# A change to a kernel

A Trainium2 kernel in Tile. Each change is traced through the code before it is run; then its result is given, and at the end why.

## The inputs

From the reference program:

~~~python
D_MODEL = 2048
BATCH = 1
SEQ = 512
DEPTH = 1
HEAD_DIM = 128
MIX_WIDTH = D_MODEL
A_HEADS = MIX_WIDTH // (2 * HEAD_DIM)
B_HEADS = MIX_WIDTH // (2 * HEAD_DIM)
A_WIDTH = A_HEADS * HEAD_DIM
B_WIDTH = B_HEADS * HEAD_DIM
DIFF_DIM = HEAD_DIM // 2
IN_WIDTH = 3 * A_WIDTH + 3 * B_WIDTH
DILATED_CONFIGS = ((128, 1), (512, 4), (2048, 16))
ROPE_THETA = 500000.0
ROPE_FRACTION = 4
D_FF = ((-(-8 * D_MODEL // 3) + 255) // 256) * 256
Q_BLOCK = 128
RMS_EPS = 1e-6
SUBLN_EPS = 1e-5
NEG_INF = -1e30
kernel_name = 'hybrid_dilated_diff_attn_encoder_block'
_drawn_inputs = setup_inputs
def setup_inputs(seed: int = 0) -> dict:
    key = jax.random.key(seed)
    ks = jax.random.split(key, 11)
    f32 = jnp.float32
    def dense(k, shape):
        return jax.random.normal(k, shape, f32) * (shape[-2] ** -0.5)
    def gain(k, shape):
        return 1.0 + 0.02 * jax.random.normal(k, shape, f32)
    return {
        'x': jax.random.normal(ks[0], (BATCH, SEQ, D_MODEL), f32),
        'norm_attn': gain(ks[1], (DEPTH, D_MODEL)),
        'w_in': dense(ks[2], (DEPTH, D_MODEL, IN_WIDTH)),
        'lambda_qk': 0.1 * jax.random.normal(ks[3], (DEPTH, 4, DIFF_DIM), f32),
        'subln': gain(ks[4], (DEPTH, 2 * DIFF_DIM)),
        'w_out': dense(ks[5], (DEPTH, MIX_WIDTH, D_MODEL)),
        'norm_ffn': gain(ks[6], (DEPTH, D_MODEL)),
        'w_gate': dense(ks[7], (DEPTH, D_MODEL, D_FF)),
        'w_up': dense(ks[8], (DEPTH, D_MODEL, D_FF)),
        'w_down': dense(ks[9], (DEPTH, D_FF, D_MODEL)),
        'norm_final': gain(ks[10], (D_MODEL,)),
    }
def setup_inputs(seed=0):
    import zlib
    import numpy as np
    out = dict(_drawn_inputs(seed))
    spreads = {}
    factors = {'norm_attn': 2.67,
     'lambda_qk': 8.0,
     'subln': 5.097,
     'norm_ffn': 4.218,
     'norm_final': 2.864}
    for name, (base, spread) in spreads.items():
        noise = np.random.default_rng([zlib.crc32(name.encode()), seed]).standard_normal(out[name].shape)
        drawn = base * np.exp(spread * noise) if base else spread * noise
        out[name] = __import__('jax').numpy.asarray(drawn.astype(out[name].dtype))
    for name, factor in factors.items():
        out[name] = (out[name] * factor).astype(out[name].dtype)
    return out
~~~

## The kernel

This version passes the check below. Parts that the changes do not touch are left out, as marked.

~~~python
import math
from contextlib import ExitStack
import numpy as np
import concourse.bass as bass
import concourse.tile as tile
from concourse import mybir
from concourse._compat import with_exitstack
F32 = mybir.dt.float32
F32R = mybir.dt.float32r
I32 = mybir.dt.int32
AF = mybir.ActivationFunctionType
OP = mybir.AluOpType
AX = mybir.AxisListType
P = 128
S = 512
D = 2048
KT = D // P
NT = S // P
H = 8
HD = 128
FF = 5632
# ... lines 22 to 29 stand in the diff
LAM_INIT = 0.8 - 0.6 * math.exp(0.0)
MAGIC = 0x5F3759DF
SWAP_A = [(i + 16) % 32 for i in range(32)]
SWAP_B = [(i + 8) % 16 for i in range(16)] + list(range(16, 32))
A_STEPS = "r0,p0,r1,p1,,,s0,,s1,,s2,t0,s3,t1,,t2,o0,t3,,,o1"
B_LAST = "r0,p0,r1,p1,p2,,,s0,,s1,,s2,t0,s3,t1,,t2,o0,t3,,o1,,n0,,,,n1"
WARM = 10
B_STEPS = "r0,p0,r1,p1,p2,,,s0,,s1,,s2,t0,s3,t1,,t2,o0,t3,,,o1,,,n0,,,,,,n1"
@with_exitstack
def encoder_block(ctx: ExitStack, tc: tile.TileContext, io):
    nc = tc.nc
    pe, act, dve, pool = nc.tensor, nc.scalar, nc.vector, nc.gpsimd
    ctx.enter_context(tc.manual_schedule(engines={mybir.EngineType.PE}))
    def enter(name, bufs, **kw):
        return ctx.enter_context(tc.tile_pool(name=name, bufs=bufs, **kw))
    const = enter("const", 1)
    tiny = enter("tiny", 6)
    wst = enter("wst", 3)
    wsh = enter("wsh", 3)
    wsl = enter("wsl", 3)
    psum = enter("psum", 8, space=bass.MemoryType.PSUM)
    work = enter("work", 4, side="right")
    def stage(name, bufs, side="left"):
        return tc.alloc_tile_pool(name=name, bufs=bufs, side=side, reuse_waits="tile")
    bigx = stage("bigx", KT)
    half = stage("half", 16, "right")
    early = stage("early", 1, "right")
    biga = stage("biga", KT, "right")
    pools = {}
    def bank():
        return psum.tile([P, 512], F32, name="bank")
    def a_tile(dt=F32R):
        return biga.tile([P, 1024], dt, name="at")
    def x_tile(dt=F32R):
        return bigx.tile([P, 1024], dt, name="xt")
    def w_tile():
# ... lines 66 to 75 stand in the diff
    order += [io["w1"][0, 0, b] for b in range(4)]
    for h in range(2 * H):
        for b in range(2):
            order += [io["w1"][h // 2, 1 + h % 2, 2 * b + i] for i in range(2)]
            if h < 2 * H - 2:
# ... lines 81 to 90 stand in the diff
    def fetch():
# ... lines 92 to 98 stand in the diff
        for s in (slice(0, 256), slice(256, 1024)) if i == 0 else (slice(0, 1024),):
            nc.sync.dma_start(st[:, s], order[i][:, s])
            act.copy(hi[:, s], st[:, s])
            dve.tensor_sub(lo[:, s], st[:, s], hi[:, s].bitcast(F32))
            if s.stop == 256:
                load_x(0)
        ready.append((hi, lo))
# ... lines 106 to 112 stand in the diff
    ident = const.tile([P, P], F32, name="ident")
    ga = const.tile([P, KT], F32, name="ga")
    gf = const.tile([P, KT], F32, name="gf")
    xh = []
    def load_x(j):
        if j:
            st = a_tile(F32)
            nc.sync.dma_start(st, io["xT"][j])
        else:
            st = first_x
            nc.sync.dma_start(st[:, 512:], io["xT"][0][:, 512:])
        for i in range(2):
            k = 2 * j + i
            src = st[:, i * 512:(i + 1) * 512]
            t = x_tile()
            act.activation(t[:, :512], src, AF.Copy, scale=ga[:, k:k + 1])
            dve.scalar_tensor_tensor(t[:, 512:], src, ga[:, k:k + 1], t[:, :512].bitcast(F32),
                                     op0=OP.mult, op1=OP.subtract)
            xh.append(t)
    def rsqrt(v, n):
        nh = small(n)
        dve.tensor_scalar_mul(nh, v, -0.5)
        y = small(n)
        dve.tensor_scalar(y.bitcast(I32), v.bitcast(I32), 1, None, op0=OP.logical_shift_right)
        dve.tensor_scalar(y.bitcast(I32), y.bitcast(I32), -1, MAGIC, op0=OP.mult, op1=OP.add)
        for _ in range(3):
            t = small(n)
            if n == 1:
                dve.scalar_tensor_tensor(t, y, nh, y, op0=OP.mult, op1=OP.mult)
            else:
                dve.tensor_mul(t, y, y)
                dve.tensor_mul(t, t, nh)
            y2 = small(n)
            dve.scalar_tensor_tensor(y2, t, 1.5, y, op0=OP.add, op1=OP.mult)
            y = y2
        return y
    def spread(cols, n=NT):
        b = bank()
        for t in range(n):
            pe.transpose(b[:, t * P:(t + 1) * P], cols[:, t:t + 1].to_broadcast([P, P]), ident)
        return b
    def mm3(out, lh, ll, rh, rl, start, stop, **kw):
        pe.matmul(out, lh, rh, start=start, stop=False, **kw)
        pe.matmul(out, lh, rl, start=False, stop=False, **kw)
        pe.matmul(out, ll, rh, start=False, stop=stop, **kw)
    rstd = const.tile([P, NT], F32, name="rstd")
    tabs = {}
    def tables():
        rb = spread(rstd)
        for n in ("ca", "sa", "cb", "sb"):
            rows = 32 if n == "sa" else P
            t = early.tile([P, 512], F32, name=n)
            nc.sync.dma_start(t[:rows], io[n])
            dve.tensor_mul(t[:rows], t[:rows], rb[:rows])
            tabs[n] = t
    def first(b):
        nc.sync.dma_start(ident, io["ident"])
        ssq = const.tile([P, 2 * NT], F32, name="ssq")
        for t in range(NT):
            for j in range(2):
                xt = a_tile(F32)
                nc.sync.dma_start(xt, io["x"][t * P:(t + 1) * P, j * 1024:(j + 1) * 1024])
                act.activation(xt, xt, AF.Square, accum_out=ssq[:, 2 * t + j:2 * t + j + 1])
                yield
                yield
        v = small(NT)
        sv = ssq.rearrange("p (t j) -> p t j", j=2)
        dve.tensor_add(v, sv[:, :, 0], sv[:, :, 1])
        dve.tensor_scalar(v, v, 1.0 / D, EPS, op0=OP.mult, op1=OP.add)
        dve.tensor_copy(rstd, rsqrt(v, NT))
        keep_v(0, b)
        for _ in range(5):
            yield
        tables()
    def unit_v(p):
        b = [bank(), bank()]
        for kb in range(4):
            wh, wl = batch()
            for k4 in range(4):
                k = kb * 4 + k4
                if p == 0 and k % 2 == 0 and k < KT - 2:
                    load_x(k // 2 + 1)
                    if k == 0:
                        fetch()
                ws = slice(k4 * 256, (k4 + 1) * 256)
                for t in range(NT):
                    xs = slice(t * P, (t + 1) * P)
                    mm3(b[t // 2][:, (t % 2) * 256:(t % 2 + 1) * 256],
                        xh[k][:, xs], xh[k][:, 512 + t * P:512 + (t + 1) * P], wh[:, ws], wl[:, ws],
                        start=k == 0 and t % 2 == 0, stop=k == KT - 1, skip_group_check=True)
                yield
        if p == 0:
            side.append(first(b))
        else:
            keep_v(p, b)
    def keep_v(p, b):
        vh, vl = a_tile(), a_tile()
        for t in range(NT):
            src = b[t // 2][:, (t % 2) * 256:(t % 2 + 1) * 256]
            o = slice(t * 256, (t + 1) * 256)
            act.activation(vh[:, o], src, AF.Copy, scale=rstd[:, t:t + 1])
            dve.scalar_tensor_tensor(vl[:, o], src, rstd[:, t:t + 1], vh[:, o].bitcast(F32),
                                     op0=OP.mult, op1=OP.subtract)
        vpair[p] = (vh, vl)
    vpair = {}
    def rope(b, group):
        m, sw = w_tile(), w_tile()
# ... lines 220 to 225 left out
    def unit_qk(h):
        bq, bk = bank(), bank()
        for kb in range(4):
            wh, wl = batch()
            for k4 in range(4):
                k = kb * 4 + k4
                for j, b in enumerate((bq, bk)):
                    ws = slice(k4 * 256 + j * P, k4 * 256 + (j + 1) * P)
                    mm3(b, wh[:, ws], wl[:, ws], xh[k][:, :512], xh[k][:, 512:],
                        start=k == 0, stop=k == KT - 1)
                yield
        side.append((attend_a if h < H else attend_b)(h, bq, bk))
    def unit_head(h):
# ... lines 239 to 241 left out
        for i in range(KT):
            next(qk)
            yield
            if h < 2 * H - 2 and i % 8 == 7:
                for _ in range(4):
                    next(values_of[0])
                    yield
        for _ in qk:
            pass
        if h % 2 and h < 2 * H - 2:
            for _ in values_of[0]:
# ... lines 253 to 255 left out
    def transposed(pt, prob, qt):
        b = bank()
        for j in range(NT):
            pe.transpose(b[:, j * P:(j + 1) * P], prob[:, j * P:(j + 1) * P], ident)
        o = slice((qt % 2) * P, (qt % 2 + 1) * P)
        bv = b.rearrange("p (j q) -> p j q", j=NT)
        th = pt[0].rearrange("p (j q) -> p j q", j=NT)[:, :, o]
        tl = pt[1].rearrange("p (j q) -> p j q", j=NT)[:, :, o]
        act.copy(th, bv)
        dve.tensor_sub(tl, bv, th.bitcast(F32))
    def values(h, pt):
        vh, vl = vpair[h // 2]
        b = bank()
        for j in range(NT):
            vs = slice(j * 256 + (h % 2) * P, j * 256 + (h % 2 + 1) * P)
            ps = slice(j * 256, (j + 1) * 256)
            mm3(b[:, :256], vh[:, vs], vl[:, vs], pt[0][:, ps], pt[1][:, ps],
                start=j == 0, stop=j == NT - 1)
        return b
    def attend_a(h, *banks):
# ... lines 276 to 278 left out
        def parts(i):
            t = a_tile()
            act.copy(t[:, :512], mid[i])
            dve.tensor_sub(t[:, 512:], mid[i], t[:, :512].bitcast(F32))
            qk.append(t)
        def scores(qt):
            q, k = qk
            b = bank()
            qs = slice(qt * P, (qt + 1) * P)
            mm3(b, q[:, qs], q[:, 512 + qt * P:512 + (qt + 1) * P], k[:, :512], k[:, 512:],
                start=True, stop=True)
            e = w_tile()
            nmx, den, r = small(1), small(1), small(1)
            o = (NT - 1 - qt) * P
            dve.tensor_tensor_reduce(e, b, bias[:, o:o + 512], -1.0, 3.0e38, OP.add, OP.min, nmx)
            act.activation(e, e, AF.Exp, bias=nmx, scale=-1.0, accum_out=den)
# ... lines 295 to 301 left out
        def out(i):
            b = values(h, pts[i])
            act.copy(mixes[h][:, i * 256:(i + 1) * 256], b[:, :256])
        mixes[h] = h_tile()
        for step in A_STEPS.split(","):
            for a in step.split():
                {"r": turned, "p": parts, "s": scores, "t": turn, "o": out}[a[0]](int(a[1]))
            yield
        done.add(h)
    def attend_b(h, *banks):
        prob, pts, qk, mid = {}, {}, [], {}
        lo, hi = slice(0, 64), slice(64, 128)
        c0, c1 = slice(0, 512), slice(512, 1024)
        def turned(i):
            mid[i] = rope(banks[i], "b")
        def parts(i):
            if i == 0:
                m, q = mid[0], a_tile()
                act.copy(q[lo, c0], m[lo])
                act.copy(q[hi, c1], m[hi])
                dve.tensor_sub(q[hi, c0], m[lo], q[lo, c0].bitcast(F32))
                dve.tensor_sub(q[lo, c1], m[hi], q[hi, c1].bitcast(F32))
                qk.append(q)
            elif i == 1:
                m, kh = mid[1], a_tile()
                act.copy(kh[lo, c0], m[lo])
                act.copy(kh[hi, c1], m[hi])
                act.copy(kh[hi, c0], m[lo])
                act.copy(kh[lo, c1], m[hi])
                qk.append(kh)
            else:
                m, kh, kl = mid[1], qk[1], a_tile()
                dve.tensor_sub(kl[lo, c0], m[lo], kh[lo, c0].bitcast(F32))
                dve.tensor_sub(kl[hi, c1], m[hi], kh[hi, c1].bitcast(F32))
                act.copy(kl[hi, c0], kl[lo, c0].bitcast(F32))
                act.copy(kl[lo, c1], kl[hi, c1].bitcast(F32))
                qk.append(kl)
        def scores(qt):
# ... lines 340 to 342 left out
            for c in range(2):
                b = bank()
                qs = slice(c * 512 + qt * P, c * 512 + (qt + 1) * P)
                cs = slice(c * 512, (c + 1) * 512)
                pe.matmul(b, q[:, qs], kh[:, cs], start=True, stop=False)
                pe.matmul(b, q[:, qs], kl[:, cs], start=False, stop=True)
                dve.tensor_reduce(nmx[:, c:c + 1], b, axis=AX.X, op=OP.max, negate=True)
# ... lines 350 to 352 left out
            dve.scalar_tensor_tensor(r, r, nlam, dens[:, qt:qt + 1], op0=OP.mult, op1=OP.mult)
            dve.scalar_tensor_tensor(e[:, :512], e[:, 512:], r, e[:, :512], op0=OP.mult, op1=OP.add)
# ... lines 355 to 359 left out
        def out(i):
            b = values(h, pts[i])
            o = slice(i * 256, (i + 1) * 256)
            act.copy(mixes[h][:, o], b[:, :256])
            act.activation(sq[:, o], b[:, :256], AF.Square)
        def norm(i):
            if i == 0:
                b = bank()
                for t in range(NT):
                    pe.matmul(b[:, t:t + 1], sq[:, t * P:(t + 1) * P], ones, start=t == 0, stop=t == NT - 1,
                              skip_group_check=True)
                u, v = small(NT), small(NT)
                dve.scalar_tensor_tensor(u, dens[:, :NT], SUB_EPS, dens[:, :NT], op0=OP.mult, op1=OP.mult)
                dve.scalar_tensor_tensor(v, b[:, :NT], 1.0 / HD, u, op0=OP.mult, op1=OP.add)
                prob["r"] = rsqrt(v, NT)
            else:
                b = spread(prob["r"])
                dve.scalar_tensor_tensor(mixes[h], mixes[h], gsub, b, op0=OP.mult, op1=OP.mult)
        mixes[h] = h_tile()
        sq = w_tile()
        dens = tiny.tile([P, 2 * NT], F32, name="dens")
        for step in (B_STEPS if h < 2 * H - 1 else B_LAST).split(","):
            for a in step.split():
                {"r": turned, "p": parts, "s": scores, "t": turn, "o": out, "n": norm}[a[0]](int(a[1]))
            yield
        done.add(h)
    rest = {}
    ssq2 = const.tile([P, 16], F32, name="ssq2")
    x1t = {}
    def unit_out(c):
        xr = []
        b = [bank() for _ in range(NT)]
# ... lines 392 to 401 stand in the diff
                    nc.sync.dma_start(piece, io["x"][t * P:(t + 1) * P, c * 512:(c + 1) * 512])
                    xr.append(piece)
            for k2 in range(2):
                k = kb * 2 + k2
                if c == 0:
                    while k not in done:
                        advance()
                    m = mix_tile(k)
                    act.copy(m[:, :512], mixes[k])
                    dve.tensor_sub(m[:, 512:], mixes[k], m[:, :512].bitcast(F32))
                    mixes[k] = m
                m = mixes[k]
                ws = slice(k2 * 512, (k2 + 1) * 512)
                for t in range(NT):
                    mm3(b[t], m[:, t * P:(t + 1) * P], m[:, 512 + t * P:512 + (t + 1) * P], wh[:, ws], wl[:, ws],
                        start=k == 0, stop=k == KT - 1)
                yield
        if c == 0:
# ... lines 420 to 428 stand in the diff
            rest[t, c] = y
        side.append(turn_x(c))
    def place(i, dt=F32):
        return pools["mx"].tile([P, 1024], dt, name=f"m{i}")
    def mix_tile(k):
        if k < 10:
            return place(k, F32R)
        j, i = divmod(k - 10, 3)
        if i == 0:
            mix_tile.last = pools["mx"].tile([P, 7, 512], F32R, name=f"w{j}")
        return mix_tile.last[:, 2 * i:2 * i + 2].rearrange("p a q -> p (a q)")
# ... lines 440 to 446 stand in the diff
    x1_kept = tc.dram_tile((NT, 4, P, 512), F32, name="x1_kept")
    acts_kept = tc.dram_tile((NF, P, 512), F32, name="acts_kept")
    r2 = const.tile([P, NT], F32, name="r2")
    def turn_x(c):
        for _ in range(3 if c < 3 else 1):
            yield
        for i in range(2 * c, 2 * c + 2):
            raw = pools["mk"].tile([P, 1024], F32, name="raw").rearrange("p (a q) -> p a q", a=4)
            sums = pools["mk"].tile([P, 1024], F32, name="sums").rearrange("p (a q) -> p a q", a=4)
            for j in range(2):
                k = 2 * i + j
                q = k % 4
                b = bank()
                for n, t in enumerate((2, 3, 0, 1) if j == 0 else range(NT)):
                    pe.transpose(b[:, n * P:(n + 1) * P], rest[t, c][:, q * P:(q + 1) * P], ident)
                act.activation(raw[:, 2 * j:2 * j + 2].rearrange("p a q -> p (a q)"), b, AF.Copy,
                               scale=gf[:, k:k + 1])
                yield
            at = (pools["xa"], f"cp{i}") if i < 6 else (pools["mx"], f"w{i - 6}")
            cp = at[0].tile([P, 7, 512], F32R, name=at[1])
            dve.tensor_sub(sums[:, 0::2], raw[:, 1::2], raw[:, 0:1].to_broadcast([P, 2, 256]))
            dve.scalar_tensor_tensor(sums[:, 1], sums[:, 0], -1.0, raw[:, 3], op0=OP.mult, op1=OP.subtract)
            dve.scalar_tensor_tensor(sums[:, 3], sums[:, 1], -1.0, raw[:, 2], op0=OP.mult, op1=OP.subtract)
            for o, src in ((slice(0, 3), raw[:, 1:4]), (slice(3, 7), sums)):
                act.copy(cp[:, o, :256], src)
                dve.tensor_sub(cp[:, o, 256:], src, cp[:, o, :256].bitcast(F32))
            x1t[i] = cp
            yield
        if c == 3:
            v = small(NT)
            dve.tensor_reduce(v, ssq2.rearrange("p (t c) -> p t c", t=NT), axis=AX.X, op=OP.add)
            dve.tensor_scalar(v, v, 1.0 / D, EPS, op0=OP.mult, op1=OP.add)
            dve.tensor_copy(r2, rsqrt(v, NT))
            yield
# ... lines 481 to 567 stand in the diff
                if i:
                    yield
# ... lines 570 to 646 stand in the diff
    so_far = {}
    def finish(t, g):
        y = rest[t, g]
        jk = w_tile()
        col = ssq3[:, t * 4 + g:t * 4 + g + 1]
        act.activation(jk, y, AF.Square, accum_out=col)
        dve.tensor_mul(y, y, gfin[g // 2][:, (g % 2) * 512:(g % 2 + 1) * 512])
        v = small(1)
        dve.scalar_tensor_tensor(v, col, 1.0 / D, so_far.get(t, epsc), op0=OP.mult, op1=OP.add)
        so_far[t] = v
        if g == 3:
            r = rsqrt(v, 1)
            for c in range(4):
                if c % 2:
                    act.activation(rest[t, c], rest[t, c], AF.Copy, scale=r)
                else:
                    dve.tensor_scalar_mul(rest[t, c], rest[t, c], r)
                nc.sync.dma_start(io["out"][t * P:(t + 1) * P, c * 512:(c + 1) * 512], rest[t, c])
    side = []
    def advance():
        for g in list(side):
            try:
                next(g)
            except StopIteration:
                side.remove(g)
    def drive(unit, rate=1):
        for _ in unit:
            for _ in range(rate):
                advance()
    warm = w_tile().bitcast(mybir.dt.bfloat16)[:, :512]
    dve.memset(warm, 0.0)
    wb = bank()
    for i in range(WARM):
        pe.matmul(wb, warm[:, :P], warm, start=i == 0, stop=i == WARM - 1)
    epsc = const.tile([P, 1], F32, name="epsc")
    dve.memset(epsc, EPS)
    act.activation(small(1), epsc, AF.Exp)
    first_x = a_tile(F32)
    nc.sync.dma_start(first_x[:, :512], io["xT"][0][:, :512])
    nc.sync.dma_start(ga, io["ga"])
    drive(unit_v(0))
    bias = early.tile([P, 896], F32, name="bias")
    nc.sync.dma_start(bias, io["bias"])
    nc.sync.dma_start(gf, io["gf"])
    gsub = const.tile([P, 1], F32, name="gsub")
    nc.sync.dma_start(gsub, io["subln"])
    dve.tensor_scalar_mul(gsub, gsub, 1.0 - LAM_INIT)
    ones = const.tile([P, 1], F32, name="ones")
    dve.memset(ones, 1.0)
    lam = w_tile()[:, :4 * 64]
    nc.sync.dma_start(lam, io["lambda_qk"].to_broadcast([P, 256]))
    dots = const.tile([P, 2], F32, name="dots")
    for i in range(2):
        dve.tensor_mul(lam[:, i * 128:i * 128 + 64], lam[:, i * 128:i * 128 + 64], lam[:, i * 128 + 64:i * 128 + 128])
        dve.tensor_reduce(dots[:, i:i + 1], lam[:, i * 128:i * 128 + 64], axis=AX.X, op=OP.add)
    act.activation(dots, dots, AF.Exp)
    nlam = const.tile([P, 1], F32, name="nlam")
    dve.tensor_sub(nlam, dots[:, 1:2], dots[:, 0:1])
    dve.tensor_scalar_add(nlam, nlam, -LAM_INIT)
    for h in range(2 * H):
        drive(unit_head(h))
    bigx.release()
    pools["mx"] = stage("mx", 1)
    for c in range(4):
# ... lines 711 to 727 stand in the diff
    x = f["x"][0]
    a = {"x": x, "xT": np.ascontiguousarray(x.T.reshape(8, 2, P, S).transpose(0, 2, 1, 3)).reshape(8, P, 1024)}
    a["ga"] = np.ascontiguousarray(f["norm_attn"][0].reshape(KT, P).T)
    a["gf"] = np.ascontiguousarray(f["norm_ffn"][0].reshape(KT, P).T)
    a["subln"] = f["subln"].reshape(P, 1)
    a["gfin"] = f["norm_final"].reshape(1, D)
    a["lambda_qk"] = f["lambda_qk"].reshape(1, 256)
    w = f["w_in"][0].reshape(4, 4, P, 2, 3, 4, 2, HD)
    w1 = np.empty((2, 4, 3, 4, P, 4, 2, HD), np.float32)
    w1[:, :, 0] = w[:, :, :, :, 2].transpose(3, 4, 0, 2, 1, 5, 6)
    for h in range(2):
        w1[:, :, 1 + h] = w[:, :, :, :, :2, :, h].transpose(3, 5, 0, 2, 1, 4, 6)
    a["w1"] = w1.reshape(H, 3, 4, P, 1024)
    a["w2"] = np.ascontiguousarray(
        f["w_out"][0].reshape(8, 2, P, 4, 512).transpose(3, 0, 2, 1, 4)).reshape(4, 8, P, 1024)
    pair = lambda w, j: w.reshape(NP, 2, P, NF, P)[:, j].transpose(2, 1, 0, 3).reshape(NF, P, 1024)
# ... lines 744 to 750 stand in the diff
        c, s = np.cos(ang.astype(np.float64)), np.sin(ang.astype(np.float64))
        cc = np.concatenate([c, c, np.ones((dim - rot, S))]) * dim ** -0.25
        ss = np.concatenate([-s, s, np.zeros((dim - rot, S))]) * dim ** -0.25
        return cc.astype(np.float32), ss.astype(np.float32)
    ca, sa = rope(32, 128)
    cb, sb = rope(16, 64)
    a["ca"], a["sa"] = ca, np.ascontiguousarray(sa[:32])
    a["cb"], a["sb"] = np.concatenate([cb, cb]), np.concatenate([sb, sb])
    dist = np.abs(np.arange(896)[None, :] - 384 - np.arange(P)[:, None])
    count = (dist <= 64).astype(np.float64)
    count += (dist <= 256) & (dist % 4 == 0)
    count += (dist <= 1024) & (dist % 16 == 0)
    a["bias"] = np.where(count > 0, np.log(np.maximum(count, 1)), -1e30).astype(np.float32)
    a["ident"] = np.eye(P, dtype=np.float32)
    return a
def _build(arrays):
    import concourse.bacc as bacc
    nc = bacc.Bacc("TRN2", target_bir_lowering=False, num_devices=1, dynamic_dma_scratch_size=1024)
    io = {n: nc.dram_tensor(n, a.shape, mybir.dt.from_np(a.dtype), kind="ExternalInput").ap()
          for n, a in arrays.items()}
    io["out"] = nc.dram_tensor("out", (S, D), F32, kind="ExternalOutput").ap()
    with tile.TileContext(nc) as tc:
        encoder_block(tc, io)
    return nc
def kernel(**inputs):
    from concourse.bass_utils import run_bass_kernel_spmd as run
    arrays = _layout({k: np.asarray(v) for k, v in inputs.items()})
    nc = _build(arrays)
    r = run(nc, [arrays], core_ids=[0])
    return r.results[0]["out"].reshape(1, S, D)
~~~

## The check

Each version is built for the chip and then run in the instruction-level simulator with its race detector on. The run must end, and the outputs must be finite and agree with the reference within bounds. A version can fail by a data race, a semaphore race, a deadlock, NaN or inf, wrong values, a read of memory that it has not written, or a refusal by the build. The simulator fills memory that was never written with NaN and refuses most reads of bytes that still belong to an earlier tile. Tile gives a tile its slot at its first write; tiles of one tag take their slots in the order in which the code first writes them, while other ready work may be reordered; a deadlock over slots is found when the kernel is built.

## Change 1, to the kernel above

~~~diff
--- before.py
+++ after.py
@@ -22,8 +22,9 @@
 NF = FF // P
 CF = 4
 NCH = NF // CF
-HC = (NCH - 1) // 2
 NP = KT // 2
+CHUNKS = [range(1 + 4 * c, min(5 + 4 * c, 20)) for c in range(5)]
+DN = 4
 LAST_OUT = 4 * 8 + 2 * H * 6 - 1
 EPS = 1e-6
 SUB_EPS = 1e-5
@@ -66,10 +67,8 @@
         return work.tile([P, 512], F32, name="wk")
     def h_tile():
         return half.tile([P, 512], F32, name="hf")
-    def y_tile():
-        return pools["ys"].tile([P, 512], F32, name="y")
-    def c_tile():
-        return pools["acts"].tile([P, 1024], F32R, name="ac")
+    def y_tile(dt=F32):
+        return pools["ys"].tile([P, 1024], dt, name="y")
     def small(n):
         return tiny.tile([P, n], F32, name=f"sm{n}")
     order = []
@@ -81,10 +80,8 @@
                 order.append(io["w1"][h // 2 + 1, 0, 2 * (h % 2) + b])
     for c in range(4):
         order += [io["w2"][c, b] for b in range(8)]
-    for p in range(2):
-        for g in range(4):
-            order += [io["w4"][c, g, b] for c in range(p * HC, (p + 1) * HC) for b in range(2)]
-    order += [io["w4"][NCH - 1, g, b] for g in range(4) for b in range(2)]
+    order += [io["w4"][0, g, 0] for g in range(4)]
+    order += [io["w4"][1, g, b] for g in range(4) for b in range(2)]
     ready = []
     state = {"next": 0}
     AHEAD = 1
@@ -92,7 +89,7 @@
         i = len(ready)
         st = wst.tile([P, 1024], F32, name="st")
         if i >= len(order) - 8:
-            hi, lo = c_tile(), c_tile()
+            hi, lo = last_pair(i - len(order) + 8)
         else:
             hi = wsh.tile([P, 1024], F32R, name="hi")
             lo = wsl.tile([P, 1024], F32R, name="lo")
@@ -106,7 +103,7 @@
     def batch():
         i = state["next"]
         state["next"] += 1
-        last = LAST_OUT if i <= LAST_OUT else len(order) - 1
+        last = next(n for n in (LAST_OUT, len(order) - 9, len(order) - 1) if i <= n)
         while len(ready) <= min(i + (AHEAD if i else 0), last):
             fetch()
         return ready[i]
@@ -392,10 +389,10 @@
         for kb in range(8):
             wh, wl = batch()
             if c == 3 and kb == 4:
-                load_gu(0)
+                load_unit(0)
             if c == 3 and kb == 7:
                 for n in PRODUCTS[:2]:
-                    make_gu(0, n)
+                    make(0, n)
             if kb == 6:
                 for t in range(NT):
                     piece = w_tile()
@@ -420,9 +417,11 @@
             after_attention()
         if c == 3:
             for n in PRODUCTS[2:4]:
-                make_gu(0, n)
+                make(0, n)
         for t in range(NT):
-            y = y_tile()
+            if t % 2 == 0:
+                pair = y_tile()
+            y = pair[:, (t % 2) * 512:(t % 2 + 1) * 512]
             dve.tensor_add(y, b[t], xr[t])
             act.activation(xr[t], y, AF.Square, accum_out=ssq2[:, t * 4 + c:t * 4 + c + 1])
             act.dma_start(x1_kept[t, c], y)
@@ -440,7 +439,7 @@
     def after_attention():
         for p in (biga, early, half):
             p.release()
-        pools["ys"] = stage("ys", 5, "right")
+        pools["ys"] = stage("ys", 3, "right")
         pools["mk"] = stage("mk", 1, "right")
         pools["xa"] = stage("xa", 1, "right")
         pools["rb2"] = pools["mk"].tile([P, 512], F32, name="rb2")
@@ -481,87 +480,110 @@
             yield
             b = spread(r2)
             dve.tensor_copy(pools["rb2"], b)
-    acts = {}
-    PRODUCTS = ("11", "s2", "s3", "s1", "12", "22", "s4")
+    PRODUCTS = ("11", "s3", "s2", "12", "s1", "22", "s4")
     OPERAND = {"11": 0, "12": 1, "s4": 2, "s1": 3, "s2": 4, "s3": 5, "22": 6}
-    made, raws, ring = [], {}, [0]
-    at = [0]
-    def load_gu(f):
-        w = {}
-        for j, n in enumerate(("11", "22", "21", "12")):
-            if n == "21":
-                w[n] = wst.tile([P, 1024], F32, name="st")
+    UNITS = [("gu", f) for f in range(NF)] + [("dn", c, u) for c in range(len(CHUNKS)) for u in range(DN)]
+    made, raws, ring, at, limit = [], {}, [0], [0], [NF * 7]
+    combos = tc.dram_tile((NF // 2, P, 7, 512), F32, name="combos")
+    def width(i):
+        return 1024 if UNITS[i][0] == "gu" else 256 * len(CHUNKS[UNITS[i][1]])
+    def load_unit(i):
+        w, n = {}, width(i)
+        src = io["w3"][UNITS[i][1]] if UNITS[i][0] == "gu" else io["w5"][UNITS[i][2], UNITS[i][1]]
+        for name, j in (("11", 0), ("21", 2), ("22", 1), ("12", 3)):
+            if name == "21":
+                w[name] = wst.tile([P, 1024], F32, name="st")[:, :n]
             else:
-                w[n] = place(at[0] % 6)
+                w[name] = place(at[0] % 6)[:, :n]
                 at[0] += 1
-            nc.sync.dma_start(w[n], io["w3"][f, j])
-        raws[f] = w
-    def make_gu(f, n):
-        if n == "11":
-            if f + 1 < NF:
-                load_gu(f + 1)
-        w = raws[f]
-        if n == "s2":
-            w["s3"] = wst.tile([P, 1024], F32, name="st")
+            nc.sync.dma_start(w[name], src[j][:, :n])
+        raws[i] = w
+    def make(i, name):
+        n = width(i)
+        if i not in raws:
+            load_unit(i)
+        w = raws[i]
+        if name == "s3":
+            w["s3"] = wst.tile([P, 1024], F32, name="st")[:, :n]
             dve.tensor_add(w["s3"], w["11"], w["21"])
+        elif name == "s2":
             w["s1"] = w["21"]
             dve.tensor_add(w["s1"], w["21"], w["22"])
             w["s2"] = w["11"]
             dve.tensor_add(w["s2"], w["s1"], w["11"])
-        elif n == "s4":
+        elif name == "12" and i + 1 < len(UNITS) and (i + 1) * 7 < limit[0]:
+            load_unit(i + 1)
+        elif name == "s4":
             w["s4"] = w["s2"]
             dve.tensor_add(w["s4"], w["s2"], w["12"])
-        i = ring[0]
+        j = ring[0]
         ring[0] += 1
-        j = i % 5
-        hi = place(6 + j, F32R) if j < 2 else wsh.tile([P, 1024], F32R, name="hi")
-        lo = place(8 + j, F32R) if j < 2 else wsl.tile([P, 1024], F32R, name="lo")
-        act.copy(hi, w[n])
-        dve.tensor_sub(lo, w[n], hi.bitcast(F32))
+        if i < NF - 1:
+            j = j % 5 if j % 5 < 2 else None
+        else:
+            j = None if j % 4 else 0
+        hi = wsh.tile([P, 1024], F32R, name="hi") if j is None else place(6 + j, F32R)
+        lo = wsl.tile([P, 1024], F32R, name="lo") if j is None else place(8 + j, F32R)
+        act.copy(hi[:, :n], w[name])
+        dve.tensor_sub(lo[:, :n], w[name], hi[:, :n].bitcast(F32))
         made.append((hi, lo))
-    def made_gu(f, i):
-        while len(made) <= min(f * 7 + i + (3 if f or i else 0), NF * 7 - 1):
-            make_gu(*divmod_gu(len(made)))
-        return made[f * 7 + i]
-    def divmod_gu(j):
-        return j // 7, PRODUCTS[j % 7]
+    def make_to(k):
+        while len(made) <= min(k, limit[0] - 1):
+            make(len(made) // 7, PRODUCTS[len(made) % 7])
+    def product_of(i, j, ahead=3):
+        make_to(i * 7 + j + ahead)
+        return made[i * 7 + j]
+    def split(dst, src):
+        act.copy(dst[:, :, :256], src)
+        dve.tensor_sub(dst[:, :, 256:], src, dst[:, :, :256].bitcast(F32))
+    four = {}
     def unit_gu(f):
-        al, be, gm, de = bank(), bank(), bank(), bank()
-        into = {"11": al, "s2": be, "s3": gm, "s1": de, "12": al, "22": gm, "s4": de}
-        left, right = slice(0, 256), slice(256, 512)
-        u2, t = w_tile(), w_tile()
-        both = pools["mk"].tile([P, 1024], F32, name=("raw", "sums")[f % 2]).rearrange("p (h n q) -> p h n q", h=2, n=2)
-        g, up = y_tile(), y_tile()
+        apart = f == 0
+        al, be, gm = bank(), bank(), bank()
+        de = bank() if apart else al
+        into = {"11": al, "s3": gm, "s2": de, "12": be, "s1": de, "22": gm, "s4": de}
+        first, second = slice(0, 256), slice(256, 512)
+        a, b, g = w_tile(), w_tile(), w_tile()
+        s1, u2, q7, c11 = a[:, first], a[:, second], b[:, first], b[:, second]
+        if f % 2 == 0:
+            four["raw"] = pools["mk"].tile([P, 1024], F32, name="raw").rearrange("p (a q) -> p a q", a=4)
+        raw = four["raw"]
+        out = (raw[:, 1], raw[:, 0]) if f % 2 == 0 else (raw[:, 2], raw[:, 3])
         def product(i, pairs):
             n = PRODUCTS[i]
-            wh, wl = made_gu(f, i)
-            o = into[n]
+            wh, wl = product_of(f, i, 3 - i if len(pairs) == 6 else 3)
+            o = into[n][:, first]
             for p in pairs:
                 x = x1t[p][:, OPERAND[n]]
                 ws = slice(p * P, (p + 1) * P)
-                pe.matmul(o, wh[:, ws], x, start=p == 0 and i < 4, stop=False, skip_group_check=True)
-                pe.matmul(o[:, left], wl[:, ws], x[:, left], start=False, stop=p == NP - 1, skip_group_check=True)
+                mm3(o, wh[:, ws], wl[:, ws], x[:, :256], x[:, 256:],
+                    start=p == 0 and n in ("11", "s3", "12") + ("s2",) * apart,
+                    stop=p == NP - 1, skip_group_check=True)
         def after(i):
             if i == 0:
-                act.copy(u2, al)
+                act.copy(s1, al[:, first])
             elif i == 1:
-                dve.tensor_add(u2, be, u2)
+                act.copy(q7, gm[:, first])
+            elif i == 2 and apart:
+                dve.tensor_add(u2, de[:, first], s1)
+                dve.tensor_add(q7, q7, s1)
             elif i == 2:
-                dve.tensor_add(t, gm, u2)
+                act.copy(u2, al[:, first])
             elif i == 3:
-                dve.tensor_add(both[:, 1].rearrange("p n q -> p (n q)"), de, t)
+                dve.tensor_add(c11, be[:, first], s1)
             elif i == 4:
-                act.copy(up[:, left], al[:, right])
-                dve.tensor_add(up[:, left], al[:, left], up[:, left])
+                dve.tensor_add(g[:, second], de[:, first], q7)
             elif i == 5:
-                dve.tensor_add(both[:, 0].rearrange("p n q -> p (n q)"), gm, u2)
-                dve.tensor_add(g.rearrange("p (h q) -> p h q", h=2), both[:, :, 0], both[:, :, 1])
+                dve.tensor_add(g[:, first], gm[:, first], u2)
                 dve.tensor_mul(g, g, pools["rb2"])
                 act.activation(g, g, AF.Silu, scale=-1.0)
-            elif i == 6:
-                dve.tensor_add(t, de, u2)
-                dve.tensor_add(up[:, right], t[:, left], t[:, right])
-        if f == 0:
+                dve.tensor_mul(out[0], c11, g[:, first])
+            elif apart:
+                dve.tensor_add(s1, de[:, first], s1)
+                dve.tensor_mul(out[1], s1, g[:, second])
+            else:
+                dve.tensor_mul(out[1], al[:, first], g[:, second])
+        if apart:
             for i in range(4):
                 product(i, range(6))
                 yield
@@ -570,77 +592,186 @@
                     yield
             while side:
                 advance()
-            for i in range(4):
-                product(i, range(6, 8))
-                after(i)
-                yield
-        else:
-            for i in range(4):
-                product(i, range(8))
-                after(i)
-                yield
-        for i in range(4, 7):
-            product(i, range(8))
+        for i in range(7):
+            product(i, range(6, 8) if apart and i < 4 else range(8))
             after(i)
             if f == NF - 1 and i == 4:
-                for n in range(2):
-                    act_tile(n)
-                    fetch()
+                act_tile(0, place(7, F32R))
+                act_tile(1, place(9, F32R))
+                fetch()
             yield
-        dve.tensor_mul(g, g, up)
-        nc.sync.dma_start(acts_kept[f], g)
-    def act_tile(f):
+        if f // 2 in CHUNKS_ALL:
+            if f % 2:
+                keep_combos(f // 2, raw)
+        else:
+            for h in range(2):
+                nc.sync.dma_start(acts_kept[f][:, h * 256:(h + 1) * 256], out[h])
+    CHUNKS_ALL = [p for c in CHUNKS for p in c]
+    def keep_combos(i, raw):
+        sums = pools["mk"].tile([P, 1024], F32, name="sums").rearrange("p (a q) -> p a q", a=4)
+        dve.tensor_sub(sums[:, 0::2], raw[:, 1::2], raw[:, 0:1].to_broadcast([P, 2, 256]))
+        dve.scalar_tensor_tensor(sums[:, 1], sums[:, 0], -1.0, raw[:, 3], op0=OP.mult, op1=OP.subtract)
+        dve.scalar_tensor_tensor(sums[:, 3], sums[:, 1], -1.0, raw[:, 2], op0=OP.mult, op1=OP.subtract)
+        for o, src in ((0, raw[:, 1:3]), (2, raw[:, 3:4]), (3, sums[:, 0:2]), (5, sums[:, 2:4])):
+            n = src.shape[1]
+            y = y_tile(F32R).rearrange("p (n q) -> p n q", n=2)[:, :n]
+            split(y, src)
+            nc.sync.dma_start(combos[i][:, o:o + n], y.bitcast(F32))
+    acts, acc, ops = {}, {}, {}
+    nr2 = const.tile([P, NT], F32, name="nr2")
+    def act_tile(f, a=None):
         if f not in acts:
-            src = y_tile()
+            src = wst.tile([P, 1024], F32, name="st")[:, :512]
             nc.sync.dma_start(src, acts_kept[f])
-            a = pools["mk"].tile([P, 1024], F32R, name=("raw", "sums")[f]) if f < 2 else c_tile()
             act.copy(a[:, :512], src)
             dve.tensor_sub(a[:, 512:], src, a[:, :512].bitcast(F32))
             acts[f] = a
         return acts[f]
-    def load_rest():
-        for t in range(NT):
-            for c in range(4):
-                y = pools["rest"].tile([P, 512], F32, name=f"rest{t}{c}")
-                nc.sync.dma_start(y, x1_kept[t, c])
-                rest[t, c] = y
+    def places_for_acc():
+        for l in range(2):
+            acc[0, l] = y_tile()
+        acc[1, 0] = y_tile()
+        acc[1, 1] = pools["mk"].tile([P, 1024], F32, name="sums")
+        acc[2, 0] = pools["mk"].tile([P, 1024], F32, name="raw")
+        w = pools["mx"].tile([P, 7, 512], F32, name="w1")
+        for j, k in enumerate(((2, 1), (3, 0), (3, 1))):
+            acc[k] = w[:, 2 * j:2 * j + 2].rearrange("p a q -> p (a q)")
+    def load_operands(c, some=slice(None)):
+        for i in CHUNKS[c][some]:
+            n = (i - 1) % 7
+            t = (pools["xa"], f"cp{n}") if n < 6 else (pools["mx"], "w0")
+            ops[i] = t[0].tile([P, 7, 512], F32R, name=t[1])
+            pool.dma_start(ops[i].bitcast(F32), combos[i])
+    def unit_first():
+        places_for_acc()
+        load_operands(0)
+        dve.tensor_scalar_mul(nr2, r2, -1.0)
+        for u in range(DN):
+            wh, wl = batch()
+            if u == 3:
+                limit[0] = len(UNITS) * 7
+                make_to(NF * 7 + 2)
+            b = [bank() for _ in range(NT)]
+            for f in range(2):
+                ws = slice(f * 512, (f + 1) * 512)
+                for t in range(NT):
+                    mm3(b[t], acts[f][:, t * P:(t + 1) * P], acts[f][:, 512 + t * P:512 + (t + 1) * P],
+                        wh[:, ws], wl[:, ws], start=f == 0, stop=f == 1)
+                yield
+            for t in range(NT):
+                o = acc[u, t // 2][:, (t % 2) * 512:(t % 2 + 1) * 512]
+                act.copy(o[:, :256], b[t][:, :256])
+                act.activation(o[:, 256:], b[t][:, 256:], AF.Copy, scale=-1.0)
+    def unit_dn(c, u):
+        pairs = CHUNKS[c]
+        apart = c > 0 and u == 0
+        if u == 0 and c > 0:
+            load_operands(c, slice(3, None))
+        if u == 1 and c + 1 < len(CHUNKS):
+            load_operands(c + 1, slice(0, 3))
+        i0 = NF + c * DN + u
+        al, be, gm = bank(), bank(), bank()
+        de = bank() if apart else al
+        into = {"11": al, "s3": gm, "s2": de, "12": be, "s1": de, "22": gm, "s4": de}
+        s1, u2 = w_tile(), w_tile()
+        r = {(h, l): acc[u, l - 1].rearrange("p (t h q) -> p t h q", t=2, h=2)[:, :, h - 1]
+             for h in (1, 2) for l in (1, 2)}
+        def flat(x):
+            return x.rearrange("p (t q) -> p t q", t=2)
+        def add(h, l, x):
+            dve.tensor_add(r[h, l], flat(x), r[h, l])
+        def product(i, some):
+            n = PRODUCTS[i]
+            wh, wl = product_of(i0, i, 3 - i if some is early else 3)
+            for p in some:
+                x = ops[p][:, OPERAND[n]]
+                ws = slice((p - pairs[0]) * 256, (p - pairs[0] + 1) * 256)
+                for t in range(2):
+                    mm3(into[n][:, t * 256:(t + 1) * 256], x[:, t * P:(t + 1) * P],
+                        x[:, 256 + t * P:256 + (t + 1) * P], wh[:, ws], wl[:, ws],
+                        start=p == pairs[0] and t == 0 and n in ("11", "s3", "12") + ("s2",) * apart,
+                        stop=p == pairs[-1], skip_group_check=True)
+        def after(i):
+            if i == 0:
+                act.copy(s1, al)
+            elif i == 1:
+                add(2, 2, gm)
+            elif i == 2 and apart:
+                dve.tensor_add(u2, de, s1)
+                add(2, 2, s1)
+                add(1, 2, s1)
+            elif i == 2:
+                act.copy(u2, al)
+            elif i == 3:
+                add(1, 1, be)
+                add(1, 1, s1)
+            elif i == 4:
+                add(2, 2, de)
+                add(2, 1, u2)
+            elif i == 5:
+                add(2, 1, gm)
+            else:
+                add(1, 2, de)
+        early = pairs[:3]
+        if apart:
+            for i in range(4):
+                product(i, early)
+                yield
+        for i in range(7):
+            product(i, pairs[3:] if apart and i < 4 else pairs)
+            after(i)
+            if i0 == len(UNITS) - 1 and i == 3:
+                prepare_last()
+            yield
+        if c == len(CHUNKS) - 1:
+            for t in range(2):
+                add_x1(t, u)
+    def add_x1(t, u):
+        x1 = w_tile()
+        nc.sync.dma_start(x1, x1_kept[t, u])
+        y = rest[t, u] = acc[u, t // 2][:, (t % 2) * 512:(t % 2 + 1) * 512]
+        for h, r in enumerate((r2, nr2)):
+            s = slice(h * 256, (h + 1) * 256)
+            dve.scalar_tensor_tensor(y[:, s], y[:, s], r[:, t:t + 1], x1[:, s], op0=OP.mult, op1=OP.add)
+    late = []
+    def late_tile():
+        n = len(late)
+        if n % 3 == 0:
+            late_tile.last = pools["xa"].tile([P, 7, 512], F32R, name=f"cp{(0, 1, 5, 2, 3)[n // 3]}")
+        late.append(late_tile.last[:, 2 * (n % 3):2 * (n % 3) + 2].rearrange("p a q -> p (a q)"))
+        return late[-1]
+    def last_pair(i):
+        if 2 <= i < 5:
+            return wsh.tile([P, 1024], F32R, name="hi"), wsl.tile([P, 1024], F32R, name="lo")
+        return late_tile(), late_tile()
+    def prepare_last():
+        for f in range(NF - CF, NF):
+            act_tile(f, late_tile())
+        load_gfin()
+        fetch()
+        fetch()
     def to_rest(t, g, b):
         dve.scalar_tensor_tensor(rest[t, g], b, r2[:, t:t + 1], rest[t, g], op0=OP.mult, op1=OP.add)
-    def unit_dn(p, g):
-        b = [bank() for _ in range(NT)]
-        fs = range(p * HC * CF, (p + 1) * HC * CF)
-        for f in fs:
-            if f % 2 == 0:
-                w = batch()
-            if g == 0:
-                act_tile(min(f + 1, fs[-1]))
-            elif g == 3:
-                act_tile(min(fs[-1] + 1 + (f - fs[0]) // 5, NF - 1))
-            a = act_tile(f)
-            ws = slice((f % 2) * 512, (f % 2 + 1) * 512)
-            for t in range(NT):
-                mm3(b[t], a[:, t * P:(t + 1) * P], a[:, 512 + t * P:512 + (t + 1) * P],
-                    w[0][:, ws], w[1][:, ws], start=f == fs[0], stop=f == fs[-1])
-            yield
-        for t in range(NT):
-            to_rest(t, g, b[t])
     def unit_last():
         w = [batch() for _ in range(8)]
         for t in range(NT):
             for g in range(4):
                 b = bank()
                 for f in range(CF):
-                    a, (wh, wl) = act_tile((NCH - 1) * CF + f), w[g * 2 + f // 2]
+                    a, (wh, wl) = acts[NF - CF + f], w[g * 2 + f // 2]
                     ws = slice((f % 2) * 512, (f % 2 + 1) * 512)
                     mm3(b, a[:, t * P:(t + 1) * P], a[:, 512 + t * P:512 + (t + 1) * P],
                         wh[:, ws], wl[:, ws], start=f == 0, stop=f == CF - 1)
                 yield
+                if t < 2:
+                    add_x1(2 + t, g)
                 to_rest(t, g, b)
                 finish(t, g)
     gfin = []
     def load_gfin():
+        gains = pools["mx"].tile([P, 7, 512], F32, name="w0")
         for j in range(2):
-            t = c_tile().bitcast(F32)
+            t = gains[:, 2 * j:2 * j + 2].rearrange("p a q -> p (a q)")
             nc.sync.dma_start(t, io["gfin"][:, j * 1024:(j + 1) * 1024].to_broadcast([P, 1024]))
             gfin.append(t)
     ssq3 = const.tile([P, 16], F32, name="ssq3")
@@ -711,17 +842,12 @@
         drive(unit_out(c), 2 if c == 0 else 1)
     for f in range(NF):
         drive(unit_gu(f))
-    for n in ("mx", "xa"):
-        pools[n].release()
-    pools["acts"] = stage("acts", 28)
-    pools["rest"] = stage("rest", 1, "right")
-    load_rest()
-    for p in range(2):
-        for g in range(4):
-            drive(unit_dn(p, g))
-    load_gfin()
+    drive(unit_first())
+    for c in range(len(CHUNKS)):
+        for u in range(DN):
+            drive(unit_dn(c, u))
     drive(unit_last())
-    for n in ("acts", "rest", "mk", "ys"):
+    for n in ("mx", "xa", "mk", "ys"):
         pools[n].release()
 def _layout(inputs):
     f = {k: np.ascontiguousarray(v) for k, v in inputs.items()}
@@ -744,7 +870,13 @@
     up, gate = f["w_up"][0], f["w_gate"][0]
     a["w3"] = np.ascontiguousarray(np.stack([pair(up, 0), pair(gate, 1), pair(gate, 0), pair(up, 1)], axis=1))
     a["w4"] = np.ascontiguousarray(
-        f["w_down"][0].reshape(NCH, 2, 2, P, 4, 512).transpose(0, 4, 1, 3, 2, 5)).reshape(NCH, 4, 2, P, 1024)
+        f["w_down"][0].reshape(NCH, 2, 2, P, 4, 512).transpose(0, 4, 1, 3, 2, 5)[[0, NCH - 1]]).reshape(2, 4, 2, P, 1024)
+    wd = f["w_down"][0].reshape(NF // 2, 2, P, DN, 2, 256)
+    w5 = np.zeros((DN, len(CHUNKS), 4, P, 4, 256), np.float32)
+    for c, pairs in enumerate(CHUNKS):
+        for j, (row, col) in enumerate(((0, 0), (1, 1), (1, 0), (0, 1))):
+            w5[:, c, j, :, :len(pairs)] = wd[pairs.start:pairs.stop, col, :, :, row].transpose(2, 1, 0, 3)
+    a["w5"] = w5.reshape(DN, len(CHUNKS), 4, P, 1024)
     def rope(rot, dim):
         inv = np.power(500000.0, -np.arange(0, rot, 2) / rot).astype(np.float32)
         ang = np.arange(S, dtype=np.float32)[None, :] * inv[:, None]
~~~

### Trace

1. Hunks in order.
 - `CHUNKS`, `DN` replace `HC`. `y_tile` becomes 1024 wide; `c_tile` goes.
 - `order` keeps `w4[0,g,0]` and `w4[1]`. `fetch` sends its last eight batches to `last_pair`; `batch` gets a third limit.
 - `unit_out`: y tiles become halves of a pair, and `ys` goes 5 to 3.
 - `make`, `load_unit`, `product_of` replace the gu forms, with a new product order, a ring over m6..m9 and wsh/wsl, and new dram `combos`.
 - `unit_gu`: 3 banks (4 when `apart`), results in `raw`, then `keep_combos`.
 - `unit_first`, `unit_dn`, `add_x1`, `late_tile`, `prepare_last`: down projection on tags cp0-5, w0, w1, m7, m9, y, raw, sums.
 - `_layout`: `w4` reduced, `w5` added. Main loop: releases moved to the end.

2. Gate/up algebra. From `turn_x`, raw[1]=B11, raw[0]=B12, raw[2]=B21, raw[3]=B22. The operands are B11, B21, B22, B11-B12, B12-B11-B22, B22-B12, B11+B22-B12-B21. With the second row negated these are Winograd's products P1, P2, P3, P5, P6, P7 and, for "22", -P4. For f>0: `al`=P1, then s2 accumulates to U2 (copied to `u2`), then s1 to U4, then s4 to C12. `be`+s1 = C11. `gm`=P7, saved in q7; `de`+q7 = C22; `gm` after "22" plus u2 = C21. Silu with scale -1 undoes the sign. For f=0, `de` starts at s2 and P1 is added by hand to q7, u2 and the last output: the same sums.

3. Does `make` overwrite a weight too early? "11" is split first, s3 reads 11 and 21, then s2 turns 21 into s1 and 11 into s2; "12", s1 and 22 are split, and s4 is added into 11 last. Nothing needed is lost.

4. PSUM bits. "11", "s3", "12" start at p==0; s2 starts only when apart. For others the bits are set by the earlier product, so the add holds. In `unit_dn` the t==0 start clears the bank's bits and t==1 overwrites at columns 256:512. The Trainium skill's PSUM page says a clear bit means overwrite and a set bit accumulate, and that `first_mm` clears the whole bank. The second start never occurs while t==1 holds a partial sum.

5. Ring slots. Units up to 42 have five slots: product k+3 takes the slot of k-2. From unit 43 there are four (m6 plus three wsh): k+3 takes that of k-1, already issued on PE. Transition: ring 300 is m6; 301, 302, 303 replace 297, 298, 299 in wsh; 304 replaces 300 in m6. Each wait points to an earlier PE instruction. m7 and m9 were last used at ring 296, so `act_tile(0, place(7))` and `place(9)` may hold them. An apart unit makes four products through `3 - i`, exactly four slots; the second pass makes a fifth only after product 0 is complete.

6. Transition through `unit_first`. wsh order is 305, 306, 307, F0, F1, F2, F3, 309, 310. F0 is fetched after product 4 (305) is issued. At u==3, 309 needs F1 and 310 needs F2, both issued; 311 comes in `unit_dn` after F3. No cycle. `wst`: 21(0), s3(0), 21(1), s3(1); s3(1) comes after 21(0) has been split as s1. Raw places m0..m5 alternate by three; unit i+2 loads after s4 of unit i.

7. Activations kept. Even f writes raw[1], raw[0]; odd writes raw[2], raw[3]; all four are written before `keep_combos`. Its parts are 0:2, 2:3, 3:5, 5:7 of seven, so every byte of `combos[i]` for i=1..19 is written. f=0,1 and 40..43 go to `acts_kept` in both halves. Pairs 1..19 cover f 2..39, so the total is 44.

8. Down algebra. `w5` shape: `wd[a:b,col,:,:,row]` is (n,P,4,256), transposed to (4,P,n,256), which fits; its j order matches the names loaded. Output half 2 is negated: `unit_first` writes it with scale -1 and `nr2` restores it. Non-apart: C22 gets gm(P7) and de(U4); C21 gets u2 and gm(P7-P4); C11 gets be and s1; C12 gets U4+P3. Apart: P1 is added to C22 and C12 separately because `de` lacks it. Both complete.

9. Operand slots by (i-1)%7. Chunk 0: cp0-3. Chunk 1: cp4, cp5, w0, then 8 in cp0 at u=0 after chunk 0. Chunk 2: 9, 10, 11 in cp1-3 (pairs 2, 3, 4 finished), 12 in cp4. Chunk 3: 13, 14, 15 in cp5, w0, cp0, 16 in cp1. Chunk 4: 17, 18, 19 in cp2, cp3, cp4. w1 is left to acc. Does any load displace a live pair? None does. Chunk 4 has three pairs, so `pairs[3:]` is empty; at u=0 the first pass has done all four products, and the `after` calls read completed banks.

10. Late tiles. Four acts plus five pairs make 14 views over cp0, cp1, cp5, cp2, cp3. At `prepare_last` eight are taken from cp0, cp1 and cp5, whose pairs 15, 16, 13 ended in chunk 3. cp2 and cp3 come in `unit_last`, after 17 and 18. Pairs 2..4 use three wsh and three wsl slots. Gains use w0, free since pair 14.

11. Accumulators. Three y slots, sums, raw and w1 give eight halves; no later `y_tile` call exists. Work tiles: three per gu unit with four slots; b(f+1) waits on a(f), finished. In `unit_out`, `turn_x(c)` takes 9 yields against 16 before the next pairs are written, so three y slots suffice. `add_x1` runs for t=0,1 at the end of chunk 4, and for rows 2,3 during t=0,1 of `unit_last`, before use.

12. Space. 36 KiB streams + 8 work + 68 mx + 84 xa + 10 mk + 12 ys = 218 KiB = 223232 B. Const and tiny are near 1.9 KB: about 225.2 KB. The limit is about 229376 - 1024 = 228352 B. It fits.

13. New engine use: `pool.dma_start` moves F32 to F32 through bitcasts, so no cast, and its target is SBUF. Each partition has one contiguous 14336 B run on both sides; 128 rows make few descriptors against the reduced scratch. Are the F32R operands rounded? `split` wrote them through F32R tiles before the store, so the loaded bits are already rounded. Whether the builder objects to a DMA producer cannot be derived from the printed lines. DVE adds have at most one PSUM input, and their PSUM outputs do not occur.

14. Weighing: no failure emerged. The riskiest new access is the Pool load of `combos` into cp tags that PE read a chunk earlier, closed by the modulo-7 rotation and Tile's tracked dram and slot dependencies. The remaining doubt is a build check on F32R operands arriving by DMA. A pass is forecast.

Verdict before the run: it passes the check (chance of passing: 77 in 100).

### Result

The version passed the check. It also gave the right result on a Trainium2 chip.

## Why change 1 passed

A near version deadlocked:

~~~text
DeadlockException: Deadlock detected!
Tile cp4_20266 (needed by I-20267, InstDMACopy from kernel.py::644) is waiting for a slot of tag 'cp4' (without tag= or offset=, a tile's tag is its name) of pool 'xa' (bufs=1); all of that tag's slots are held by cp4_18688.
Tile cp5_20494 (needed by I-20495, InstDMACopy from kernel.py::644) is waiting for a slot of tag 'cp5' (without tag= or offset=, a tile's tag is its name) of pool 'xa' (bufs=1); all of that tag's slots are held by cp5_18690.
[cut]
~~~

From that version to this one:

~~~diff
--- before.py
+++ after.py
@@ -104,5 +104,5 @@
         i = state["next"]
         state["next"] += 1
-        last = LAST_OUT if i <= LAST_OUT else len(order) - 1
+        last = next(n for n in (LAST_OUT, len(order) - 9, len(order) - 1) if i <= n)
         while len(ready) <= min(i + (AHEAD if i else 0), last):
             fetch()
~~~

If the first late batch is fetched before `prepare_last()` has taken any late view, its `last_pair` takes the first two `late_tile()` views, which lie in the tag `cp0` tile, and those views are last read in `unit_last`. The fourth `batch()` of `unit_first` has index `len(order) - 9`. `AHEAD` is 1, so without a cap it would fetch `len(order) - 8` there, while `ops[1]` still has to use `cp0`. The late tile would then come between `ops[1]` and `ops[8]` in the order of that tag, and `xa` has one slot per tag. `ops[8]` would wait for a tile whose last reader comes after all of `unit_dn`.

The middle limit `len(order) - 9` in `next(n for n in (LAST_OUT, len(order) - 9, len(order) - 1) if i <= n)` stops that fetch. The late tiles are then first written from `prepare_last()` on, when the earlier tiles of their tags were already written in code order.

The near version had only `LAST_OUT` and `len(order) - 1`. Its message names `cp4_20266` and `cp5_20494` waiting behind `cp4_18688` and `cp5_18690`. Likely these are the loads of pairs 12 and 13 behind pairs 5 and 6, stuck because chunk 1 cannot finish without pair 8. The printed part does not name `cp0`. The rule, slots by first write in code order, comes from the stated Tile behaviour; the message shows the deadlock. The near version never reached a chip; this one gave the right result on one.

The trace in hindsight. The forecast was right. Steps 9 and 10 carried it: the modulo-7 rotation of pairs and the 14 late views over `cp0`, `cp1`, `cp5`, `cp2`, `cp3`. The line that mattered most was left untested: step 1 notes that `batch` "gets a third limit", and no step runs the fetch at index `len(order) - 9`, though step 10 assumes the late tiles begin at `prepare_last`. Step 14 names the Pool loads as riskiest and credits the rotation, without the cap that protects it. The result settles step 13's doubt for this kernel: the builder accepts the F32R operands that the DMA on `pool` loads here from the dram tile `combos`.

To carry over. When a prefetcher's last batches move into tiles whose tags other data still rotates through, run the lookahead at the last index before them and check that its cap keeps the first write of the late tile behind every earlier user of that tag.
